# A change to a kernel

A Trainium2 kernel in Tile. Each change is traced through the code before it is run; then its result is given, and at the end why.

## The inputs

From the reference program:

~~~python
D_MODEL = 2048
BATCH = 1
SEQ = 256
DEPTH = 1
GRID_W = 64
GM_GROUPS = 8
GM_HEAD = 128
GM_WIDTH = GM_GROUPS * GM_HEAD
CHUNK = 128
NA_HEADS = 16
NA_HEAD_DIM = 64
NA_WIDTH = NA_HEADS * NA_HEAD_DIM
NA_KR = 8
NA_KC = 16
N_BRANCH = 2
IN_COLS = 2 * GM_WIDTH + 3 * NA_WIDTH + N_BRANCH * D_MODEL
D_FF = 5504
CONV_W = 3
RMS_EPS = 1e-6
LN_EPS = 1e-5
NEG_INF = -1e30
kernel_name = "hybrid_gmlp_natten_convffn_encoder"
_drawn_inputs = setup_inputs
def setup_inputs(seed: int = 0) -> dict:
    key = jax.random.key(seed)
    ks = jax.random.split(key, 17)
    f32 = jnp.float32
    n = lambda k, s: jax.random.normal(k, s, f32)
    return {
        "x": n(ks[0], (BATCH, SEQ, D_MODEL)),
        "norm_mix": 1.0 + 0.1 * n(ks[1], (DEPTH, D_MODEL)),
        "w_in": n(ks[2], (DEPTH, D_MODEL, IN_COLS)) * D_MODEL ** -0.5,
        "gm_ln_g": 1.0 + 0.1 * n(ks[3], (DEPTH, GM_WIDTH)),
        "gm_ln_b": 0.01 * n(ks[4], (DEPTH, GM_WIDTH)),
        "gm_w_s": n(ks[5], (DEPTH, GM_GROUPS, CHUNK, CHUNK)) * CHUNK ** -0.5,
        "gm_b_s": 1.0 + 0.1 * n(ks[6], (DEPTH, GM_GROUPS, CHUNK)),
        "na_rpb": 0.5 * n(ks[7], (DEPTH, NA_HEADS, 2 * NA_KR - 1, 2 * NA_KC - 1)),
        "w_branch": n(ks[8], (DEPTH, GM_WIDTH + NA_WIDTH, D_MODEL)) * GM_WIDTH ** -0.5,
        "w_out": n(ks[9], (DEPTH, D_MODEL, D_MODEL)) * D_MODEL ** -0.5,
        "norm_ffn": 1.0 + 0.1 * n(ks[10], (DEPTH, D_MODEL)),
        "w_up": n(ks[11], (DEPTH, D_MODEL, 2 * D_FF)) * D_MODEL ** -0.5,
        "conv_k": n(ks[12], (DEPTH, CONV_W, 2 * D_FF)) * CONV_W ** -0.5,
        "conv_b": 0.01 * n(ks[13], (DEPTH, 2 * D_FF)),
        "w_down": n(ks[14], (DEPTH, D_FF, D_MODEL)) * D_FF ** -0.5,
        "norm_final": 1.0 + 0.1 * n(ks[15], (D_MODEL,)),
    }
def setup_inputs(seed=0):
    import zlib
    import numpy as np
    out = dict(_drawn_inputs(seed))
    spreads = {}
    factors = {'gm_ln_b': 8.0, 'conv_b': 8.0}
    for name, (base, spread) in spreads.items():
        noise = np.random.default_rng([zlib.crc32(name.encode()), seed]).standard_normal(out[name].shape)
        drawn = base * np.exp(spread * noise) if base else spread * noise
        out[name] = __import__('jax').numpy.asarray(drawn.astype(out[name].dtype))
    for name, factor in factors.items():
        out[name] = (out[name] * factor).astype(out[name].dtype)
    return out
~~~

## The kernel

This version passes the check below. Parts that the changes do not touch are left out, as marked.

~~~python
from contextlib import ExitStack
import concourse.bass as bass
import concourse.tile as tile
from concourse import mybir
from concourse._compat import with_exitstack
from concourse.masks import make_identity
F32 = mybir.dt.float32
BF16 = mybir.dt.bfloat16
F32R = mybir.dt.float32r
AF = mybir.ActivationFunctionType
OP = mybir.AluOpType
AX = mybir.AxisListType
PSUM = bass.MemoryType.PSUM
T = 256
D = 2048
NT = T // 128
KD = D // 128
GMW = 1024
GMG = 8
HEADS = 16
NAW = 1024
DFF = 5504
NF = DFF // 128
IN_COLS = 2 * GMW + 3 * NAW + 2 * D
U0, V0, Q0, K0, VA0, GA0, GB0 = 0, 1024, 2048, 3072, 4096, 5120, 7168
RPB_R, RPB_C = 15, 31
NEG = -1e30
ROWS = T // 64
NBLK = 4
WIN = 32
WIN0 = (0, 8, 24, 32)
HPG = 4
RUN = (ROWS - 1) * RPB_C + WIN
RMS_EPS = 1e-6
LN_EPS = 1e-5
LOAD_AHEAD = 5
SPLIT_AHEAD = 3
WAKE = 9
V_QUADS, V_ORDER = ((5,), (0, 1, 6, 7, 8, 9, 10, 11, 12, 13, 2, 3, 4, 5, 14, 15))
VA_QUADS, VA_ORDER = ((2, 4, 6), (6, 7, 0, 1, 2, 3, 10, 11, 4, 5, 14, 15, 12, 13, 8, 9))
X_TURN = ((0, 0), (3, 1), (4, 2), (5, 3), (1, 4), (2, 5), (6, 6), (7, 9))
SPLIT_TO = (2, 4, 4, 7, 8, 8, 11, 12, 12)
STATS_AT, NORM_AT, LN_AT, LATE_AT, ATTN_AT = ((7, 8, 10, 11, 13, 14, 15, 16), 17, 31, 33, 2)
LOAD_ROWS, LOAD_WS, LOAD_LN, LOAD_LATE = ((8, 11, 14, 17), 30, (24, 26, 28), 20)
GELU_AT = (21, 18)
X_SUMS = ((1, 5, 6), (2, 12, 13), (6, 18, 19))
GATE_KEPT, GATE_MADE = (1, 2, 6), (0, 3, 4)
GATE_QUADS = ((0, 1, 2, 4, 5, 6),) * 2
GATE_ORDER = ((2, 3, 0, 1, 4, 5, 10, 11, 12, 13, 6, 7, 8, 9, 14, 15), (8, 9, 6, 7, 12, 13, 14, 15, 2, 3, 0, 1, 4, 5, 10, 11))
GATE_SPLIT = ({0: (2, 4, 3), 3: (1, 2, 1)}, {3: (2, 2, 2), 0: (4, 2, 1)})
GATE_TILES = (0, 1, 2, 0, 1, 2, 2, 1, 0)
GATE_FIRST = (40, (44, 46, 48, 48), (49, 51))
GATE_JOB = (3, (6, 6, 7, 7), (9, 12))
# ... lines 54 to 66 stand in the diff
DOWN_PAIRS = (2, 3, 5, 6, 7, 9, 10, 11, 13, 14, 15, 16, 17, 18)
DOWN_QUADS = ((1, 3, 5, 6, 7, 9, 10, 11, 13, 14, 15, 17, 18, 19), (1, 2, 4, 5, 6, 8, 9, 10, 12, 13, 14, 16, 17, 18))
DOWN_SPLIT = (2, 6, 10, 14, 17)
DOWN_JOBS = ((0, 2), (4, 6), (8, 10), (12, 14), (16, 18))
DOWN_LEADS = ({2: (4, 16, 16), 3: (5,), 5: (8,), 6: (7, 8, 8)}, {})
TWICE_AT = -15
FIN_AT = 36
@with_exitstack
def trunk_kernel(ctx, tc, x, x_t, vecs, w_in, ln_g, ln_b, w_st, b_s, rpb, w_branch, w_out, w_up, w_down,
                 norm_final, out):
    nc = tc.nc
    ctx.enter_context(tc.manual_schedule())
    def pool(name, side="left", bufs=1, space=None):
        kw = {} if space is None else {"space": space}
        st = ExitStack()
        p = st.enter_context(tc.tile_pool(name=name, bufs=bufs, side=side, reuse_waits="tile", **kw))
        return p, st
    def keep(name, side="left", bufs=1, space=None):
        p, st = pool(name, side, bufs, space)
        ctx.push(st)
        return p
    psum = keep("psum", bufs=8, space=PSUM)
    const = keep("const")
    wpool = keep("weights")
    tmp = keep("tmp")
    hpool = keep("hT")
    turns, turns_st = pool("turns")
    turns = {"p": turns}
    ypool, y_st = pool("yT", "right")
    junk = tmp.tile([128, 512], F32, name="junk")
    def bank():
        return psum.tile([128, 512], F32, name="bank")
    pieces = []
    def plan(src, row0, nk, blocks):
        first = len(pieces)
        for k in range(0, nk, 2):
            pieces.append((src, row0 + k * 128, min(2, nk - k), blocks, 128 * src.shape[-1]))
        return first
    def plan_wide(src, row0, order, c0):
        first = len(pieces)
        for k in order:
            pieces.append((src, row0 + k * 128, 2, (c0, 512, 1, 0), 512))
        return first
    raw, split_t = {}, {}
    whole, units, halved = {}, {}, set()
    n_loaded = [0]
    n_split = [0]
    def load_to(n):
        while n_loaded[0] < min(n, len(pieces)):
            i = n_loaded[0]
            n_loaded[0] += 1
            if i in preload:
                for f in preload[i]:
                    f()
            src, r0, kn, (c0, cn, nb, cs), step = pieces[i]
            if i in halved:
                kn = 1
            w = wpool.tile([128, 2, 512], F32, name="wraw", bufs=LOAD_AHEAD)
            ld = src.shape[-1]
            if i == 0:
                for k in range(kn):
                    nc.sync.dma_start(w[:, k, :cn], src[r0:r0 + 128, c0 + k * step:c0 + k * step + cn])
            elif nb == 1:
                nc.sync.dma_start(
                    w[:, :kn, :cn],
                    bass.AP(tensor=src.tensor, offset=src.offset + r0 * ld + c0,
                            ap=[[ld, 128], [step, kn], [1, cn]]))
            else:
                for b in range(nb):
                    nc.sync.dma_start(
                        w[:, :kn, b * cn:(b + 1) * cn],
                        bass.AP(tensor=src.tensor, offset=src.offset + r0 * ld + c0 + b * cs,
                                ap=[[ld, 128], [step, kn], [1, cn]]))
            raw[i] = w
            if i in whole:
                whole[i] = w
    def split_to(n):
        while n_split[0] < min(n, len(pieces)):
            i = n_split[0]
            n_split[0] += 1
            src, r0, kn, (c0, cn, nb, cs), step = pieces[i]
            w = raw.pop(i)
# ... lines 149 to 189 left out
    def spread_products(g, ps, i, h, l):
        kind, n0, nk, m, acts, done = g
        k0 = 2 * (i - n0)
        def high(k):
            for b, p in enumerate(ps):
                nc.tensor.matmul(p, h[:, k - k0, b * 128:(b + 1) * 128], acts(k), start=k == 0, stop=k == nk - 1)
        def low(k):
            for b, p in enumerate(ps):
# ... lines 198 to 215 left out
            st, sp = k == 0, k == nk - 1
            p = ps[b][:, :m]
            xh = a[:, 0, b * 128:(b + 1) * 128]
            xl = a[:, 1, b * 128:(b + 1) * 128]
            nc.tensor.matmul(p, xh, h[:, kk, :m], start=st, stop=False)
            nc.tensor.matmul(p, xl, h[:, kk, :m], start=False, stop=False)
            nc.tensor.matmul(p, xh, l[:, kk, :m], start=False, stop=sp)
    lows = []
    def run_group(g, by_block=0):
        kind, n0, nk, m, acts, done = g
        nblk = NT if kind == "nat" else m // 128
        n1 = n0 + (nk + 1) // 2
        ps = None
        for i in range(n0, n1 - by_block):
            begin(i)
            h, l = split_t.pop(i)
            if ps is None:
                ps = [bank() for _ in range(nblk)]
            if kind == "ws":
                spread_products(g, ps, i, h, l)
                continue
            for b in range(nblk):
                products(g, ps, i, b, h, l)
        if not by_block:
            done(ps, n1)
            return
        for b in range(nblk):
            for i in range(n1 - by_block, n1):
                if b == 0:
                    begin(i)
                products(g, ps, i, b, *split_t[i])
            done(ps, b)
    def wide(src, row0, order, c0, acts, quads, room, done, sums=None, stored=None, split=None, late=False, lead=4, behind=(), ahead={}):
        n0 = plan_wide(src, row0, order, c0)
        boxes = {}
        for q in quads:
            i = n0 + 2 * q
            k = order[2 * q]
            units[i], units[i + 1] = 1, 2
            b = boxes[q] = {}
            ready = split[0].get(k // 2) if split else None
            if stored:
                b["acts"] = {}
                at(i - (ready[0] if ready else ahead.get(k // 2, lead)), lambda b=b, k=k: stored(k // 2, b["acts"]))
            else:
                b["acts"] = sums[k]
            if ready:
                halved.add(i)
                for n, lead in zip(("13", "24"), ready[-2:]):
                    at(i - lead, lambda b=b, k=k, n=n: split[1](k // 2, b, n))
                continue
            whole[i] = whole[i + 1] = None
            halves = late and q == quads[0]
            at(i - 3, lambda i=i, b=b, halves=halves: weight_sums(i, b, room, halves))
            if halves:
                at(i - 2, lambda b=b: b.pop("rest")())
            at(i - (1 if q in behind else 2), lambda b=b: weight_sums_split(b, room))
        return ("wide", n0, order, acts, quads, boxes, done)
    def sum_acts_at(i, j, box, pair, room, name, early=False):
        at(i, lambda: act_sums(pair(), box, room, early))
        at(j, lambda: act_sums_split(box, room, name))
    def triple(p, x, h, l, st, sp, **kw):
        xh, xl = x
        nc.tensor.matmul(p, xh, h, start=st, stop=False, **kw)
        nc.tensor.matmul(p, xl, h, start=False, stop=False, **kw)
        nc.tensor.matmul(p, xh, l, start=False, stop=sp, **kw)
    def act_blocks(w, a11, a21, a12, a22):
        s3, n1, p2, s4 = (w[:, n * 128:(n + 1) * 128] for n in range(4))
        nc.vector.tensor_sub(s3, a11, a21)
        nc.vector.tensor_sub(n1, a22, a21)
        nc.vector.tensor_add(p2, n1, a11)
        nc.vector.tensor_sub(s4, a12, p2)
    def act_sums(a, box, room, early):
        w = room("f", F32)
        f = w[:, 0].rearrange("p (k t) -> p k t", k=2)
        if early:
            for kk in range(2):
                nc.scalar.activation(f[:, kk], xr[:, 2 * a + kk], AF.Copy, scale=gmix[:, 2 * a + kk:2 * a + kk + 1])
        else:
            nc.vector.tensor_add(f, a[:, :, 0, :].bitcast(F32), a[:, :, 1, :].bitcast(F32))
# ... lines 296 to 302 stand in the diff
        w = box.pop("w")
        o = room(name, F32R)
        nc.scalar.activation(o[:, 0], w[:, 1], AF.Copy)
        nc.vector.tensor_sub(o[:, 1], w[:, 1], o[:, 0].bitcast(F32))
        box["s"], box["tile"] = sums_of(o), o
    def sums_of(o):
        return [(o[:, 0, n * 128:(n + 1) * 128], o[:, 1, n * 128:(n + 1) * 128]) for n in range(4)]
    def weight_sums(i, box, room, halves=False):
        r0, r1 = whole.pop(i), whole.pop(i + 1)
        t13, t24 = room("t13", F32), room("t24", F32)
        box["w"] = (t13, t24)
        def rest():
            nc.vector.tensor_add(t24[:, 1], t13[:, 0], r1[:, 1])
            nc.vector.tensor_add(t24[:, 0], r1[:, 0], t24[:, 1])
        nc.vector.tensor_add(t13[:, 0], r0[:, 0], r0[:, 1])
        nc.vector.tensor_add(t13[:, 1], r0[:, 1], r1[:, 1])
        if halves:
            box["rest"] = rest
        else:
            rest()
    def weight_sums_split(box, room):
        u = []
        for name, t in zip(("13", "24"), box.pop("w")):
            h, l = room("h" + name, F32R), room("l" + name, F32R)
            nc.scalar.activation(h, t, AF.Copy)
            nc.vector.tensor_sub(l, t, h.bitcast(F32))
            u.append((h, l))
        split_sums(box, u)
    def split_sums(box, u):
        box["t"] = {1: [x[:, 0] for x in u[0]], 3: [x[:, 1] for x in u[0]],
                    2: [x[:, 1] for x in u[1]], 4: [x[:, 0] for x in u[1]]}
    def run_wide(g, tail=0):
        kind, n0, order, acts, quads, boxes, done = g
        n1 = n0 + len(order)
        P = C = None
        begun = set()
        def first(t, c):
            new = (t, c) not in begun
            begun.add((t, c))
            return new
        def x_of(k, t):
            a = acts(k)
            return a[:, 0, t * 128:(t + 1) * 128], a[:, 1, t * 128:(t + 1) * 128]
        def plain(i, t, c):
            h, l = split_t[i]
            added = tail and (t, c) == (NT - 1, 1)
            kw = {"skip_group_check": True} if added else {}
            triple(C[t][c], x_of(order[i - n0], t), h[:, c], l[:, c], first(t, c), i == n1 - 1, **kw)
        for i in range(n0, n1 - tail):
            begin(i)
            q, r = divmod(i - n0, 2)
            if C is None and q in quads:
                c = [bank() for _ in range(8)]
                P, C = [c[0], c[3], c[5], c[4]], [c[1:3], c[6:]]
            elif C is None:
                c = [bank() for _ in range(4)]
                C = [c[:2], c[2:]]
            if q not in quads:
                for t, c in ((0, 0), (0, 1), (1, 0), (1, 1)) if i > 1 else ((0, 0), (1, 0), (0, 1), (1, 1)):
                    plain(i, t, c)
                split_t.pop(i)
                continue
            st, sp = q == quads[0], q == quads[-1]
            k, k1 = order[2 * q:2 * q + 2]
            if r == 0:
                if P is None:
                    P = [bank() for _ in range(4)]
                (h0, l0), (h1, l1) = split_t[i], split_t[i + 1]
                triple(P[0], x_of(k, 0), h0[:, 0], l0[:, 0], st, sp)
                triple(C[0][0], x_of(k1, 0), h1[:, 0], l1[:, 0], first(0, 0), False)
                triple(C[0][1], boxes[q]["acts"]["s"][3], h1[:, 1], l1[:, 1], first(0, 1), False)
                split_t.pop(i)
                split_t.pop(i + 1)
                continue
            S, W = boxes[q]["acts"]["s"], boxes[q]["t"]
            triple(P[1], S[1], *W[1], st, sp)
            triple(P[3], S[0], *W[3], st, sp)
            triple(P[2], S[2], *W[2], st, sp)
            triple(C[1][0], x_of(k1, 1), *W[4], first(1, 0), False)
            if sp:
# ... lines 383 to 486 left out
    first_rooms = ("t13", "t24", "h13", "h24", "l13", "l24", "s0", "s1", "s2")
    def first_room(name, dt):
        return ypool.tile([128, 2, 512], dt, name=f"y{first_rooms.index('t13' if name == 'f' else name)}")
# ... lines 490 to 599 left out
    at_pool = {}
    def ev_va_sums(P, i):
        def go():
            va = at_pool["va"] = [first_room(n, F32) for n in ("t13", "t24")]
            at_pool["va4"] = [[v[:, c] for c in range(2)] for v in va]
            post_sums(P, at_pool["va4"], junk)
        at(i + 1, go)
    def ev_va(ps, i):
        add_sums(ps, at_pool["va4"])
        va = at_pool["va"]
# ... lines 610 to 612 left out
        def windows(r):
            for b in range(NBLK):
                c0 = (r % 2) * 64 + WIN0[b]
                nc.gpsimd.dma_start(at_pool["v"][r * WIN:(r + 1) * WIN, b, :],
# ... lines 617 to 625 left out
    def ev_qk(j):
        def done(ps, i):
            a = turns["p"].tile([128, 4, T], F32, name="tk")
            for n, p in enumerate(ps):
                nc.scalar.activation(a[:, n], p[:, T:], AF.Copy)
                nc.vector.tensor_add(a[:, n], p[:, :T], a[:, n])
            def spread():
                rb = st1["rb"]
                q = at_pool["p"].tile([128, 2, T], F32, name="qp")
# ... lines 635 to 638 left out
                at_pool["qk", j] = (q, a)
# ... lines 640 to 642 left out
    def bias_start(i, g):
        A = at_pool["p"]
# ... lines 645 to 654 left out
        def keep_window(b):
            t, half = divmod(b, 2)
            own = slice(half * 64, (half + 1) * 64)
            bias = at_pool["bias", g][own, t]
# ... lines 659 to 675 left out
        def mask(t):
            if t == 0:
                at_pool["bias", g] = A.tile([128, NT, HPG, 128], F32, name="bias")
# ... lines 679 to 684 left out
    def attend(j, i):
        A = at_pool["p"]
        box = {}
        last = HEADS // 4 - 1
        def scores():
            q, a = at_pool.pop(("qk", j))
# ... lines 691 to 702 left out
            bias = at_pool["bias", j].rearrange("p t (s m) n -> p s t (m n)", s=2)
# ... lines 704 to 731 left out
        def apply():
            pT = box["pT"]
            pp = bank()
            for m in range(2):
                for b in range(NBLK):
                    for s in range(2):
                        h, q = 4 * j + 2 * m + s, (b % 2) * 64
                        nc.tensor.matmul(pp[s * 64:(s + 1) * 64, m * T + b * 64:m * T + (b + 1) * 64],
                                         at_pool["v"][:, b, h * 64:(h + 1) * 64],
                                         pT[:, 4 * s + 2 * (b // 2) + m, q:q + 64],
                                         start=True, stop=True, skip_group_check=True)
            at_pool["done"] = at_pool.get("done", 0) + 2
            for m in range(2):
                y, v = yT[GMG + 2 * j + m], packed(pp[:, m * T:(m + 1) * T])
                nc.scalar.activation(in_blocks(y[:, 0, :]), v, AF.Copy)
                nc.vector.tensor_sub(in_blocks(y[:, 1, :]), v, in_blocks(y[:, 0, :]).bitcast(F32))
        def point():
            if j > 1:
                at_pool["apply", j - 2]()
            if j:
                at_pool["turn", j - 1]()
            scores()
        def behind():
            at_pool["apply", j - 1]()
            turn()
        at_pool["turn", j], at_pool["apply", j] = turn, apply
        at(i, point)
        for n in range(2):
            at(i + 1 + n, lambda n=n: soft(range(4 * n, 4 * n + 4)))
            at(i + 4 + n, lambda n=n: weigh(range(4 * n, 4 * n + 4)))
        if j == last:
            at(i + 7, behind)
            at(i + 11, apply)
    mg = {}
    def gate_tile(br):
        mg["t", br] = mg["p"].tile([128, NT, 1024], F32, name=f"g{br}")
    def ev_gate(br, j):
        def done(ps, i):
            if j == 0:
                gate_tile(br)
            g = mg[br, j] = mg["t", br][:, :, j * 512:(j + 1) * 512]
            for t in range(NT):
                nc.scalar.activation(g[:, t, :], ps[t], AF.Sigmoid, scale=st1["r"][:, t:t + 1])
        return done
    def ev_gate_sums(br):
        def done(P, i):
            def go():
                gate_tile(br)
                mg["x", br] = [[mg["t", br][:, t, c * 512:(c + 1) * 512] for c in range(2)] for t in range(NT)]
                post_sums(P, mg["x", br], junk)
            at(i + 1, go)
        return done
    def ev_gate_wide(br):
        def done(ps, i):
            g = mg["t", br]
            add_sums(ps, mg["x", br])
            def sigmoid():
                for t in range(NT):
                    nc.scalar.activation(g[:, t, :], g[:, t, :], AF.Sigmoid, scale=st1["r"][:, t:t + 1])
            at(i + 1, sigmoid)
            for c in range(2):
                mg[br, 2 + c] = g[:, :, c * 512:(c + 1) * 512]
        return done
    def ev_branch(br, j):
        def done(ps, i):
            g = mg[br, j]
            for t in range(NT):
                nc.vector.tensor_mul(g[:, t, :], ps[t], g[:, t, :])
            if br == 1:
                both = [g[:, t, :] for t in range(NT)]
                if j == 1:
                    both = [room_f(2 + t) for t in range(NT)]
                mg["both", j] = both
                for t in range(NT):
                    nc.vector.tensor_add(both[t], g[:, t, :], mg[0, j][:, t, :])
                at(i + 1 if j == 3 else g_m2[0][1] + TURN_LATE if j == 1 else i + 2, lambda: turn_m(j))
        return done
    def open_m(half):
        p, mg["m_st", half] = pool(f"mT{half}")
        for c in range(half * 4, half * 4 + 4):
            mg["mT"] += new_pair(p, f"m{c}")
            mg["pairs"].append(pair_of[p, f"m{c}"])
# ... lines 814 to 820 stand in the diff
        ps = [bank() for _ in range(2)]
        for k2, p in enumerate(ps):
            for kk in range(2):
                c = k2 * 2 + kk
                for t in range(NT):
                    nc.tensor.transpose(p[:, kk * T + t * 128:kk * T + (t + 1) * 128],
                                        g[t][:, c * 128:(c + 1) * 128], ident)
        for k2, p in enumerate(ps):
            k = j * 4 + k2 * 2
            if k // 2 in OUT_PAIRS:
                nc.scalar.activation(room_f(k // 2), p, AF.Copy)
            split_pair(p, mg["mT"][k:k + 2], None)
    rs = {}
    def ev_sums(j, room):
        def done(P, i):
            x2 = rs["x2"]
            p1, p5, p6, p7 = P
            x11, x12, x21, x22 = (x2[:, t, c * 512:(c + 1) * 512] for t in range(2) for c in (j, j + 1))
            m = {}
            def first_half():
                ab, cd = room("t13", F32), room("t24", F32)
                m["v"], m["u3"], m["w"] = cd[:, 0], cd[:, 1], ab[:, 0]
                nc.scalar.activation(ab[:, 0], p1, AF.Copy)
                nc.vector.tensor_add(x11, p1, x11)
                nc.vector.tensor_sub(ab[:, 1], ab[:, 0], p6)
                nc.vector.tensor_add(m["v"], p5, ab[:, 1])
                nc.vector.tensor_add(m["u3"], p7, ab[:, 1])
                nc.vector.tensor_add(m["w"], p5, m["u3"])
            def second_half():
                nc.vector.tensor_sub(x12, x12, m["v"])
                nc.vector.tensor_add(x21, x21, m["u3"])
                nc.vector.tensor_sub(x22, x22, m["w"])
            at(i + 1, first_half)
            at(i + 2, second_half)
        return done
    def load_residual(j):
        nc.gpsimd.dma_start(rs["x2"][:, :, j * 512:(j + 1) * 512],
                            bass.AP(tensor=x.tensor, offset=x.offset + j * 512,
                                    ap=[[D, 128], [128 * D, NT], [1, 512]]))
    def ev_out(g):
        def done(ps, i):
            x2 = rs["x2"]
            for t in range(NT):
                for c in range(2):
                    v = x2[:, t, (2 * g + c) * 512:(2 * g + c + 1) * 512]
                    nc.vector.tensor_add(v, ps[t][c], v)
            def squares(j):
                for t in range(NT):
                    nc.scalar.activation(junk, x2[:, t, j * 512:(j + 1) * 512], AF.Square,
                                         accum_out=rs["ss"][:, t, j:j + 1])
            for c in range(2):
                at(i + TURN_X2[g] + c, lambda j=2 * g + c: turn_x2(j))
                at(i + 3 + c, lambda j=2 * g + c: squares(j))
            if g == 1:
                at(i + 5, norm2)
        return done
    def norm2():
        s = const.tile([128, NT], F32, name="ss2")
        nc.vector.tensor_reduce(s, rs["ss"], axis=AX.X, op=OP.add)
        r = rstd("n2", s, D, RMS_EPS)
        at(cur[0] + 3, lambda: rs.__setitem__("rb", bcast_cols(r)))
    def turn_x2(j):
        x2 = rs["x2"]
        for k2 in range(2):
            p = bank()
            for kk in range(2):
                c = j * 4 + k2 * 2 + kk
                for t in range(NT):
                    nc.tensor.transpose(p[:, kk * T + t * 128:kk * T + (t + 1) * 128],
                                        x2[:, t, c * 128:(c + 1) * 128], ident)
            k = j * 4 + k2 * 2
            rs["h", k], rs["h", k + 1] = new_pair(hpool, f"h{k // 2}")
            split_pair(p, (rs["h", k], rs["h", k + 1]), gffn[:, k:k + 2])
    ff = {}
    def three(t):
        return t.rearrange("p a b -> p (a b)")[:, :768].rearrange("p (a b) -> p a b", a=2)
    def fourth(pair, n):
        return ff["ap"][pair][:, 0, n, 128:]
    def ev_up(f0, nb):
        def done(ps, i):
# ... lines 901 to 953 left out
        nc.scalar.activation(junk, columns_of(t, j) if v is None else v, AF.Square, accum_out=fin["ss"][:, t, j:j + 1])
# ... lines 955 to 1031 left out
    w_br, w_o, w_u, w_d = w_branch[0], w_out[0], w_up[0], w_down[0]
    xt = lambda k: xT[k]
    s_room = {}
    def sums_room(name, dt):
        return s_room["p"].tile([128, 2, 512], dt, name=name)
# ... lines 1037 to 1047 left out
    for n, (q, i, j) in enumerate(X_SUMS):
        sum_acts_at(i, j, first_sums[2 * q], lambda q=q: q,
                    lambda name, dt, i=i: first_room("s2" if name == "f" and i < 16 else name, dt), f"s{n}", True)
    g_u = [stationary(w_in2, 0, KD, U0 + j * 512, 512, 1, 0, xt, ev_u(j)) for j in range(2)]
    def g_qk(j):
        return stationary(w_in2, 0, KD, Q0 + j * 256, 256, 2, K0 - Q0, xt, ev_qk(j))
    def g_gate(br, j):
        return natural(w_in2, 0, KD, (GA0, GB0)[br] + j * 512, 512, xt, ev_gate(br, j))
    def g_branch(br, j):
        return natural(w_br, br * 1024, 8, j * 512, 512, lambda k: yT[br * 8 + k], ev_branch(br, j))
    g_at = [g_qk(0), g_gate(0, 0), g_qk(1), g_gate(1, 0), g_qk(2), g_gate(0, 1), g_qk(3), g_gate(1, 1),
            g_branch(0, 0), g_branch(0, 1)]
    g_m = [g_branch(1, 0), g_branch(1, 1)]
    m_sums = {2 * q: {} for q in OUT_PAIRS}
    g_kept, x_kept = {}, {}
    gate_turn, gate_held = [0], {}
    def split_read(kept, g, tile_of, queue=nc.gpsimd):
        def read(pair, box, n):
            u = box.setdefault("u", [])
            u.append([tile_of(pair, p + n) for p in "hl"])
            for t, src in zip(u[-1], kept[pair, g][n]):
                queue.dma_start(t.bitcast(F32), src)
            if len(u) == 2:
                split_sums(box, u)
        return read
    def kept_sums(pair, box):
        held = [s for p, s in gate_held.values() if p == pair]
        if held:
            box["s"] = held[0]
            return
        n = GATE_TILES[gate_turn[0]]
        gate_turn[0] += 1
        o = sums_room(f"s{n}", F32R)
        nc.sync.dma_start(o.bitcast(F32), x_kept[pair])
        box["s"] = sums_of(o)
        gate_held[n] = pair, box["s"]
    g_gw = [wide(w_in2, 0, GATE_ORDER[br], (GA0, GB0)[br] + 1024, xt, GATE_QUADS[br], sums_room,
                 (ev_gate_sums(br), ev_gate_wide(br)), stored=kept_sums, lead=(2, 4)[br], behind=((), (0,))[br],
                 split=(GATE_SPLIT[br], split_read(g_kept, br, lambda pair, name: sums_room("k" + name, F32R), nc.sync)))
            for br in range(2)]
    g_m2 = [g_branch(br, j) for j in (2, 3) for br in range(2)]
    out_room = {n: f"h{m}" for m, n in enumerate(("s0", "s1", "s2", "s3", "h13", "l13", "h24", "l24"))}
    def out_sums_room(name, dt):
        if name in ("s0", "s1", "s2", "s3"):
            return hpool.tile([128, 2, 512], dt, name=out_room[name])
        return sums_room("l24" if name == "f" else name, dt)
    def split_ahead(src, kept, room, high, queue, pair, g, c0, load_at, adds, splits, later, raw=None, last=False):
        box = {}
        def load():
            w = box["w"] = (at_pool[raw] if raw else room()).tile([128, 4, 512], F32, name="tw")
            ld = src.shape[-1]
            queue.dma_start(w, bass.AP(tensor=src.tensor, offset=src.offset + pair * 256 * ld + c0,
                                           ap=[[ld, 128], [128 * ld, 2], [1, 1024]]))
        def add(d, a, b):
            w = box["w"]
            nc.vector.tensor_add(w[:, d], w[:, a], w[:, b])
        def split(c):
            w = box["w"][:, c:c + 2]
            h = box[c] = room().tile([128, 2, 512], F32R, name=high(c))
            nc.scalar.activation(h, w, AF.Copy)
            nc.vector.tensor_sub(w.bitcast(F32R), w, h.bitcast(F32))
        def write(c, n):
            for dst, v in zip(kept[pair, g][n], (box[c].bitcast(F32), box["w"][:, c:c + 2])):
                queue.dma_start(dst, v)
        at(load_at, load)
        for i, (d, a, b) in zip(adds, ((0, 0, 1), (1, 1, 3), (3, 0, 3), (2, 2, 3))):
            if last:
                at(i - 1, lambda i=i, d=d, a=a, b=b: at(i, lambda: add(d, a, b)))
            else:
                at(i, lambda d=d, a=a, b=b: add(d, a, b))
        for i, c, name in zip(splits, (0, 2), ("13", "24")):
            at(i, lambda c=c: split(c))
            at(i + later, lambda c=c, name=name: write(c, name))
    def split_rows(name, pair, g):
        return {m: [dram.tile([128, 2, 512], F32, name=f"{name}_{h}{m}_{pair}_{g}") for h in "hl"]
                for m in ("13", "24")}
    def out_split_tile(pair, name):
        if pair == OUT_SET:
            return hpool.tile([128, 2, 512], F32R, name=out_room[name])
        return rs["twice"].tile([128, 2, 512], F32R, name=name)
    t_kept = {}
# ... lines 1129 to 1136 stand in the diff
    for n, (pair, br) in enumerate((pair, br) for br in range(2) for pair in GATE_SPLIT[br]):
        g_kept[pair, br] = split_rows("gate", pair, br)
        i, (a, b, c) = (g_at[2 * n][1], GATE_JOB) if n else (0, GATE_FIRST)
        split_ahead(w_in2, g_kept, lambda: at_pool["jobs"],
                    lambda c: f"th{c}", nc.sync, pair, br, (GA0, GB0)[br] + 1024, i + a, [i + k for k in b],
                    [i + k for k in c], 3, "jobs2" if n else "jobs")
    def keep_sums(q):
        nc.gpsimd.dma_start(x_kept[q], first_sums[2 * q]["tile"].bitcast(F32))
    for n, q in enumerate(GATE_KEPT):
        at(KEEP_AT[n], lambda q=q: keep_sums(q))
    for q in GATE_KEPT + GATE_MADE:
        x_kept[q] = dram.tile([128, 2, 512], F32, name=f"xsums{q}")
    def sums_job(q, i, j, tiles):
        box = {}
        def sums():
            w, box["o"] = tiles()
            box["w"], a = w, x_pairs[q]
            f = w[:, 0].rearrange("p (k t) -> p k t", k=2)
            nc.vector.tensor_add(f, a[:, :, 0, :].bitcast(F32), a[:, :, 1, :].bitcast(F32))
            act_blocks(w[:, 1], *(f[:, k, t * 128:(t + 1) * 128] for k in range(2) for t in range(2)))
        def split():
            w, o = box["w"], box["o"]
            nc.scalar.activation(o[:, 0], w[:, 1], AF.Copy)
            nc.vector.tensor_sub(o[:, 1], w[:, 1], o[:, 0].bitcast(F32))
        at(i, sums)
        at(j, split)
        at(j + 2, lambda: nc.gpsimd.dma_start(x_kept[q], box["o"].bitcast(F32)))
    def in_y(names):
        return [ypool.tile([128, 2, 512], dt, name=n) for n, dt in zip(names, (F32, F32R))]
    def in_jobs():
        t = at_pool["jobs2"].tile([128, 4, 512], F32, name="tw")
        return t[:, :2], t[:, 2:].bitcast(F32R)
    for q, i, j, w, o in GATE_SUMS:
        sums_job(q, i, j, lambda w=w, o=o: in_y((w, o)))
    sums_job(GATE_MADE[-1], g_at[8][1] + GATE_LATE, g_at[8][1] + GATE_LATE + 1, in_jobs)
    for n, q in enumerate(OUT_PAIRS):
        i = g_m2[0][1] + OUT_SUMS[n]
        at(i, lambda n=n, q=q: turned_sums(q, m_sums[2 * q]))
        at(i + 1, lambda n=n, q=q: act_sums_split(m_sums[2 * q], out_sums_room, f"s{n}"))
    g_up = []
    for f in range(0, NF, 2):
        nb = min(2, NF - f)
        g_up.append(stationary(w_u, 0, KD, f * 128, nb * 128, 2, DFF, lambda k: rs["h", k], ev_up(f, nb)))
    h_room = {n: f"h{i}" for i, n in enumerate(("t13", "t24", "h13", "h24", "l13", "l24", "s0", "s1"))}
    def down_room(name, dt):
        return hpool.tile([128, 2, 512], dt, name=h_room[name])
    def stored(pair, box):
        first = "turn" not in ff
        n = ff["turn"] = -1 if first else (ff["turn"] + 1) % 3
        if first:
            o = three(down_room("l24", F32R))
        elif n == 2:
            o = ff["third"].tile([128, 2, 384], F32R, name="s2")
        else:
            o = three(down_room(f"s{n}", F32R))
        nc.gpsimd.dma_start(o.bitcast(F32), ff["kept"][pair])
        box["s"] = [(o[:, 0, n * 128:(n + 1) * 128], o[:, 1, n * 128:(n + 1) * 128]) for n in range(3)]
        box["s"].append((fourth(pair, 0), fourth(pair, 1)))
    def down_split_tile(pair, name):
        return ff["twice"].tile([128, 2, 512], F32R, name=name)
    d_kept = {}
    def down_order(g):
        free = [p for p in range(NF // 2) if p not in DOWN_PAIRS]
        kept = list(DOWN_PAIRS)
        pairs = [(kept if q in DOWN_QUADS[g] else free).pop(0) for q in range(NF // 2)]
        return tuple(2 * p + kk for p in pairs for kk in range(2)) + (NF - 1,)
    g_dn = [wide(w_d, 0, down_order(g), g * 1024, lambda k: ff["a"][k], DOWN_QUADS[g], down_room,
                 (ev_sums(2 * g, down_room), ev_down if g == 0 else finish), stored=stored,
                 ahead={p: n[0] for p, n in DOWN_LEADS[g].items()},
                 split=({p: DOWN_LEADS[g].get(p, (6, 6)) for p in DOWN_SPLIT}, split_read(d_kept, g, down_split_tile))) for g in range(2)]
    ff["kept"] = {p: dram.tile([128, 2, 384], F32, name=f"sums{p}") for p in DOWN_PAIRS}
    for p, turn in zip(DOWN_SPLIT, DOWN_JOBS):
        for g in range(2):
            d_kept[p, g] = split_rows("down", p, g)
            i = g_up[turn[g]][1]
            split_ahead(w_d, d_kept, lambda: ff["more"], lambda c: "so", nc.gpsimd, p, g, g * 1024, i, range(i + 6, i + 10), (i + 10, i + 12), 0)
    first_chunk = X_TURN[1][0]
    preload[2] = [lambda: load_xt(2 * first_chunk, 1)]
    preload[3] = [lambda: load_xt(2 * first_chunk + 1, 1)]
    for n, (c, _) in enumerate(X_TURN[2:]):
        preload.setdefault(n + 4, []).append(lambda c=c: load_xt(2 * c, 2))
    for n, i in enumerate(LOAD_ROWS):
# ... lines 1219 to 1225 left out
        at(i, lambda c=c: x_chunk(c))
    def x_stats(c, t):
        nc.scalar.activation(junk, xs[:, t, c * 512:(c + 1) * 512], AF.Square, accum_out=xsq[:, t, c:c + 1])
    for n, i in enumerate(STATS_AT):
        at(i, lambda n=n: x_stats(*divmod(n, 2)))
# ... lines 1231 to 1239 left out
    for n, (dst, src) in enumerate(((gm_pool["g"], ln_g), (gm_pool["b"], ln_b),
# ... lines 1241 to 1244 left out
    def open_attn():
        xin_st.close()
        A, at_pool["st"] = pool("attn")
        at_pool["p"] = A
        at_pool["v"] = A.tile([128, NBLK, NAW], F32, name="vw")
        bias_start(g_u[1][1] + 2, 0)
        at_pool["jobs"], at_pool["jobs_st"] = pool("jobs")
# ... lines 1252 to 1256 left out
    run_group(g_at[0])
    G_st.close()
    at_pool["jobs2"], jobs2_st = pool("jobs2")
    mg["p"], mg_st = pool("merge", "right")
    mg["fp"], f_st = pool("turned", "right")
    for g in g_at[1:]:
        run_group(g)
    run_group(g_m[0])
    assert at_pool["done"] == HEADS // 2
    jobs2_st.close()
    at_pool["jobs_st"].close()
    at_pool["st"].close()
# ... lines 1269 to 1296 left out
    for half in (1, 0):
        mg["m_st", half].close()
# ... lines 1299 to 1310 left out
    def open_third():
        turns_st.close()
        ff["third"], third_st = pool("third")
# ... lines 1314 to 1340 left out
def kernel(**inputs):
# ... lines 1342 to 1359 left out
    for i, (shape, dtype) in enumerate(_OUTS):
# ... lines 1361 to 1367 left out
~~~

## The check

Each version is built for the chip and then run in the instruction-level simulator with its race detector on. The run must end, and the outputs must be finite and agree with the reference within bounds. A version can fail by a data race, a semaphore race, a deadlock, NaN or inf, wrong values, a read of memory that it has not written, or a refusal by the build. The simulator fills memory that was never written with NaN and refuses most reads of bytes that still belong to an earlier tile. Tile gives a tile its slot at its first write; tiles of one tag take their slots in the order in which the code first writes them, while other ready work may be reordered; a deadlock over slots is found when the kernel is built. The race detector takes semaphore waits and drains, with what follows from them, as order. Queue order serves between TensorE's matmuls and transposes, except in the row-tile case below; on another engine it does not order a compute instruction's write after an earlier compute instruction's read, whatever the distance. It also counts as data races, when nothing orders them, two engines on one PSUM bank and 32-partition quadrant, reads included; two matmuls from different row tiles of one tiling mode into one bank and quadrant; and two Pool instructions in which different Q7 cores both read or both write the same 16 partitions, the cores being counted from each operand's start partition. A wait on an engine's compute instruction covers its earlier compute instructions. Most reads of SBUF or PSUM bytes last written under another tensor's name are refused, padding included.

## Change 1, to the kernel above

~~~diff
--- before.py
+++ after.py
@@ -54,13 +54,14 @@
 GATE_SUMS = ((0, 38, 40, "y4", "y5"), (3, 39, 40, "y6", "y7"))
 GATE_LATE, Y_LATE, TURN_LATE = 7, 44, 2
 KEEP_AT = (22, 25, 29)
-OUT_PAIRS = (0, 1, 2, 3, 4)
-OUT_SUMS = (1, 3, 6, 9, 13)
-OUT_QUADS = ((1, 2, 3, 4, 5),) * 2
+OUT_PAIRS = (0, 1, 2, 3, 4, 5)
+OUT_SUMS = (1, 3, 6, 9, 13, 17)
+OUT_QUADS = ((1, 2, 3, 4, 5), (0, 1, 2, 3, 4, 5))
 OUT_ORDER = ((10, 11, 0, 1, 6, 7, 2, 3, 8, 9, 4, 5, 12, 13, 14, 15),) * 2
 OUT_SET = 3
 OUT_JOB = (10, (15, 15, 15, 15), (17, 20))
-OUT_SPLIT = ({3: (16, 14), 4: (5, 5)}, {3: (12, 10), 4: (12, 10)})
+OUT_SPLIT = ({3: (16, 14), 4: (5, 5)}, {5: (6, 5), 3: (8, 7), 4: (6, 5)})
+OUT_THIRD = (5, 1), 8, (10, 10, 11, 11), (12, 13)
 TURN_X2 = (13, 1)
 Y_GAP = 224
 PAD = 16
@@ -296,7 +297,7 @@
         act_blocks(w[:, 1], *(f[:, k, t * 128:(t + 1) * 128] for k in range(2) for t in range(2)))
         box["w"] = w
     def turned_sums(q, box):
-        f, w = mg["f", q], out_sums_room("f", F32)
+        f, w = mg["f", q], sums_room("t13", F32) if q == 5 else out_sums_room("f", F32)
         act_blocks(w[:, 1], *(f[:, n * 128:(n + 1) * 128] for n in range(4)))
         box["w"] = w
     def act_sums_split(box, room, name):
@@ -814,7 +815,7 @@
     mg["mT"], mg["pairs"] = [], []
     def room_f(q):
         if ("f", q) not in mg:
-            mg["f", q] = mg["fp"].tile([128, 512], F32, name=f"f{q}")
+            mg["f", q] = mg["fp"].tile([128, 512], F32, name=f"f{q % 5}")
         return mg["f", q]
     def turn_m(j):
         g = mg["both", j]
@@ -1129,8 +1130,15 @@
     g_o = [wide(w_o, 0, OUT_ORDER[g], g * 1024, lambda k: mg["mT"][k], OUT_QUADS[g], sums_room,
                 (ev_sums(2 * g, sums_room), ev_out(g)), m_sums, split=(OUT_SPLIT[g], split_read(t_kept, g, out_split_tile)), late=g == 0) for g in range(2)]
     dram = keep("dram", space=bass.MemoryType.DRAM)
-    for n, (pair, g) in enumerate((pair, g) for g in range(2) for pair in OUT_SPLIT[g]):
+    third, load_third, add_third, split_third = OUT_THIRD
+    out_jobs = [(pair, g) for g in range(2) for pair in OUT_SPLIT[g] if (pair, g) != third]
+    for n, (pair, g) in enumerate([*out_jobs, third]):
         t_kept[pair, g] = split_rows("out", pair, g)
+        if (pair, g) == third:
+            i = g_at[0][1]
+            split_ahead(w_o, t_kept, lambda: at_pool["jobs"], lambda c: f"th{c}", nc.gpsimd, pair, g, g * 1024, i + load_third,
+                        [i + a for a in add_third], [i + a for a in split_third], 0, raw="jobs2")
+            continue
         i = g_at[2 * n][1]
         split_ahead(w_o, t_kept, lambda: at_pool["jobs"], lambda c: f"th{c}", nc.sync, pair, g, g * 1024, i + OUT_JOB[0], [i + a for a in OUT_JOB[1]],
                     [i + a for a in OUT_JOB[2]], 4, last=True)
~~~

### Trace

1. The diff, hunk by hunk.
- Constants: pair 5 joins `OUT_PAIRS`, with sums at offset 17. `OUT_QUADS[1]` gains quad 0. `OUT_SPLIT[1]` gains pair 5 and shorter leads. `OUT_THIRD` is new.
- `turned_sums`: for q = 5 the scratch is tag `t13` of the sums room.
- `room_f`: tag `f{q % 5}`, so pair 5 shares the slot of `f0`.
- Job loop: `(5, 1)` gets its own `split_ahead` on `nc.gpsimd`, with raw tile `tw` from `jobs2`, split tiles `th0`/`th2` from `jobs`, and four new DRAM tiles.

2. Index map. `OUT_ORDER` gives pairs 5,0,3,1,4,2,6,7 for q = 0..7. `OUT_QUADS[0]` covers pairs 0,3,1,4,2; `OUT_QUADS[1]` adds pair 5 at q = 0. In `wide`, k = 10 for q = 0, and `m_sums` has key `2 * 5` = 10. In group 0 q = 0 stays plain. The keys agree.

3. Timeline for the output phase. Let N = `g_m2[0][1]`. Each branch group has nk = 8, so 4 pieces; four groups end at N+16. `g_o[0]` is N+16..N+31 and `g_o[1]` N+32..N+47.

4. Does `f5` overwrite `f0` too early? `turn_m(2)` makes pairs 4 and 5 (k = 8, 10). It comes from `ev_branch(1, 2)`, done at N+8, so `at(i + 2)` = N+10. The only reader of `mg["f", 0]` is `turned_sums(0)` at N+1, emitted earlier. `room_f(2 + t)` for j = 1 touches only f2 and f3. The slot wait lies on an earlier instruction, so neither a cycle nor stale bytes arise. The read of `f5` is at N+17, after its ScalarE copy at N+10.

5. Is `t13` free at N+17? The first summed quad of `g_o[0]` is q = 1, i = N+18: `weight_sums` at N+15, `rest` at N+16, `weight_sums_split` at N+16, which reads `t13` last. The scratch is taken at N+17; `act_blocks` writes all 512 columns of `w[:, 1]`; `act_sums_split` at N+18 reads just that half. The next `t13` is for q = 3 (i = N+22) at N+19; q = 2 is pair 3, which is split and takes none. The old choice, `l24`, would still be needed by matmuls at N+19. The new choice fits exactly between neighbours.

6. Where do the sums of pair 5 live? `f"s{n}"` with n = 5 gives `s5`; `out_sums_room` sends only s0..s3 to `hpool`, so `s5` is a new 4 KiB tag of the sums room. ScalarE writes `o[:, 0]`, VectorE `o[:, 1]`, both before matmuls at N+32 and N+33. Both halves are fully written. The room total cannot be formed: the pool's opening and its neighbours lie in left-out lines. This remains a space risk.

7. Does the turned pool still stand at N+17? `f_st` closes in left-out lines 1269 to 1296 or thereabouts. Formerly its last read was N+13. The printed `turn_m(3)` at `i + 1` = N+17 still reads the merge tiles, so the right-hand pool under it stands then; the closing line of the turned pool itself is unseen. No fault can be read from printed lines.

8. Split reads into the `twice` pool. Pair 4 of group 0: q = 4, i = N+24, read at N+19, used through N+25. Pair 5 of group 1: i = N+32, leads 6 and 5, so reads at N+26 ("13") and N+27 ("24"), used at N+33. Pair 4 of group 1: i = N+40, reads at N+34 and N+35. Each refill is emitted after the last matmul on the earlier tile. With the old lead 12 the last one would have started at N+28, inside pair 5's life; 6 avoids that.

9. Pair 3 goes to `hpool` h4..h7: group 0 used through N+21; group 1 read at N+28 and N+29, used at N+37. `turn_x2(0)` rewrites h0, h1 at N+32+13 = N+45, after the last use of s0..s3 at N+43 (q = 5). That is in order.

10. PSUM. `g_o[1]` now takes `c = [bank() for _ in range(8)]` at N+32, because q = 0 is in quads. Group 0's four P banks are read by `first_half` at N+28, and its C banks in `ev_out`'s `done`, called before `g_o[1]` starts. All eight old tiles thus have earlier readers. First writes go P[0]=c0, C[0][0]=c1, C[0][1]=c2, P[1]=c3, P[3]=c4, P[2]=c5, C[1][0]=c6: tile order. P is read at N+44 (last quad N+43), before `turn_x2` asks for banks at N+45. A hook taking a bank at N+33 is not printed; `squares` uses `junk`.

11. The new job. Let S = `g_at[0][1]`. Is `at_pool["jobs2"]` set at S+8? `g_at[0]` has 8 pieces, S..S+7, and the pool opens right after `run_group(g_at[0])`; the hook at S+8 falls in `g_at[1]`. It is set.

12. Tags of the job. `tw` of `jobs2`: loaded S+8, adds S+10 and S+11, splits S+12 and S+13, writes the same points (later = 0, registered after the split). The next `jobs2` `tw` is gate job n = 1, S+16+3 = S+19. `th0` at S+12 and `th2` at S+13; the output job n = 0 takes them at S+17 and S+20, gate job 1 at S+25 and S+28. The first gate job writes at points 52 and 54; V and VA take 16 pieces each and U 16, which puts S at 48, so it ends at S+6. No lives cross.

13. Arithmetic of the adds: w0 = B11+B12, w1 = B12+B22, w3 = w0+B22, w2 = B21+w3. This equals `weight_sums`: t13 = (w0, w1), t24 = (w2, w3). Rows pair·256 and column g·1024 = 1024 are correct for (5, 1). The write to DRAM precedes the read at N+26, and these are pool tiles, whose dependencies are tracked.

14. Order among DMAs: the Trainium skill's DMA page says that two DMAs on one queue are unordered without a completion wait; the rewritten rows are read only through tracked tiles, so that wait is generated. The other four jobs keep n = 0..3, as `third` is enumerated last, and so their `g_at[2 * n]` is unchanged.

15. Weighing. The riskiest new access is `t13` at N+17, closed by the split at N+16 and the next use at N+19; the `twice` refill at N+34 is closed by the matmuls at N+33. What remains open is the 4 KiB of `s5` and the unseen close of the turned pool. The forecast is a pass.

Verdict before the run: it passes the check (chance of passing: 70 in 100).

### Result

The version passed the check. It also gave the right result on a Trainium2 chip.

## Why change 1 passed

A near version deadlocked:

~~~text
DeadlockException: Deadlock detected!
Tile wraw_5428 (needed by I-5429, InstDMACopy from kernel.py::131) is waiting for a slot of tag 'wraw' (without tag= or offset=, a tile's tag is its name) of pool 'weights' (bufs=5); all of that tag's slots are held by wraw_5266, wraw_5303, wraw_5342, wraw_5373, wraw_5405.
Tile l24_5282 (needed by I-5283, InstTensorTensor from kernel.py::285) is waiting for a slot of tag 'l24' (without tag= or offset=, a tile's tag is its name) of pool 'sums' (bufs=1); all of that tag's slots are held by l24_5279.
[cut]
~~~

From that version to this one:

~~~diff
--- before.py
+++ after.py
@@ -56,5 +56,5 @@
 KEEP_AT = (22, 25, 29)
 OUT_PAIRS = (0, 1, 2, 3, 4, 5)
-OUT_SUMS = (1, 3, 6, 9, 13, 16)
+OUT_SUMS = (1, 3, 6, 9, 13, 17)
 OUT_QUADS = ((1, 2, 3, 4, 5), (0, 1, 2, 3, 4, 5))
 OUT_ORDER = ((10, 11, 0, 1, 6, 7, 2, 3, 8, 9, 4, 5, 12, 13, 14, 15),) * 2
@@ -298,5 +298,5 @@
         box["w"] = w
     def turned_sums(q, box):
-        f, w = mg["f", q], out_sums_room("f", F32)
+        f, w = mg["f", q], sums_room("t13", F32) if q == 5 else out_sums_room("f", F32)
         act_blocks(w[:, 1], *(f[:, n * 128:(n + 1) * 128] for n in range(4)))
         box["w"] = w
~~~

It passed because the sums of pair 5 get scratch that is free when VectorE needs it. With N = `g_m2[0][1]`, `g_o[0]` starts at N+16. Its first summed quad, q = 1, has i = N+18. There `weight_sums_split` runs at `i - 2` = N+16 and writes `h13`, `l13`, `h24` and `l24`, whose last readers are the matmuls at N+19.

In the near version `turned_sums(5, ...)` also ran at N+16, and `out_sums_room("f", F32)` gave it `l24`. The message shows that: `l24_5282`, needed by I-5283 (an InstTensorTensor, by line number the `nc.vector.tensor_sub(s3, a11, a21)` of `act_blocks`), waits for the one slot of its tag in `sums`, held by `l24_5279`. That holder is likely the quad's split tile. VectorE would stand waiting for matmuls that come later, while `wraw_5428` finds all five slots taken. The rest of the cycle is cut.

The passing line, `sums_room("t13", F32) if q == 5`, at offset 17 takes a tag last read by the split at N+16 and next taken by `weight_sums` at N+19 (q = 3). The scratch ends at N+18. Pairs 0 to 4 still use `l24`, but at N+13 at the latest, with the split at N+14. The message shows only that the one slot is held; that it is freed only after all its readers is Tile's rule, since a tile's release depends on all its accessors. `l24` at 17 and `t13` at 16 were not run.

The trace in hindsight. The forecast was right. Step 5 decided it: it placed the split at N+16, the scratch at N+17, its last read at N+18 and the next `t13` at N+19, and said that `l24` "would still be needed by matmuls at N+19", which is the near version's fault. Step 6 left the 4 KiB of `s5` open and step 7 the close of the turned pool; the result settles both for this build. Step 7's place for that close is a guess at left-out lines. Step 10's read of P at N+44 rests partly on the left-out end of `run_wide`, and step 12's S = 48 on a plan order that is not fully printed.

To carry over. When a change adds one more user of a single-slot scratch tag in a hand-ordered schedule, list that tag's previous last reader and next writer around the new point, including readers on another engine that are emitted later.
